# A change to a kernel

A Trainium2 kernel in raw Bass. Each change is traced through the code before it is run; then its result is given, and at the end why.

## The inputs

From the reference program:

~~~python
D_MODEL = 2048
BATCH = 1
SEQ = 256
DEPTH = 1
CTX_LEN = 256
GRID_W = 64
EPS = 1e-6
N_MOD = 6
CONV_DIM = 2048
CONV_WIDTH = 31
DN_HEADS = 16
DN_DK = 128
DN_DV = 128
DN_QK = DN_HEADS * DN_DK
DN_V = DN_HEADS * DN_DV
SHORT_CONV = 5
CHUNK = 64
PEER_HEADS = 8
PEER_KEYS = 128
PEER_EXPERTS = PEER_KEYS * PEER_KEYS
PEER_QDIM = 256
PEER_HALF = PEER_QDIM // 2
PEER_TOPK = 16
PEER_BLOCK = 128
COL_GLU = 2 * CONV_DIM
COL_QKV = 2 * DN_QK + DN_V
COL_Z = DN_V
COL_AB = 4 * DN_HEADS
COL_BR = 2 * D_MODEL
IN_COLS = COL_GLU + COL_QKV + COL_Z + COL_AB + COL_BR
BRANCH_WIDTH = 1024
N_BRANCH = 3
A_HEADS = 8
A_KEY = 128
A_VAL = BRANCH_WIDTH // A_HEADS
A_FDIM = A_HEADS * A_KEY
A_CHUNK = 64
B_HEADS = 8
B_HDIM = BRANCH_WIDTH // B_HEADS
B_CONV = 4
B_C = 8.0
C_HDIM = 64
C_HEADS = BRANCH_WIDTH // C_HDIM
C_GROUPS = 2
C_STATE = 128
C_CONV = 4
C_CHUNK = 128
C_CONV_DIM = BRANCH_WIDTH + 2 * C_GROUPS * C_STATE
IN_COLS_2 = sum(SPLITS)
_first_inputs = second_inputs
def setup_inputs(seed=0):
    out = dict(first_inputs(seed))
    for name, value in second_inputs(seed + 1).items():
        if name != "x":
            out[name + "_2"] = value
    return out
def setup_inputs(seed=0):
    import zlib
    import numpy as np
    out = dict(_drawn_inputs(seed))
    spreads = {}
    factors = {'conv_b': 3.73,
     'conv_ln_g': 2.973,
     'conv_ln_b': 5.666,
     'dn_norm_g': 3.004,
     'ssd_d_2': 28.961}
    for name, (base, spread) in spreads.items():
        noise = np.random.default_rng([zlib.crc32(name.encode()), seed]).standard_normal(out[name].shape)
        drawn = base * np.exp(spread * noise) if base else spread * noise
        out[name] = jnp.asarray(drawn.astype(out[name].dtype))
    for name, factor in factors.items():
        out[name] = (out[name] * factor).astype(out[name].dtype)
    return out
~~~

## The kernel

This version passes the check below. Parts that the changes do not touch are left out, as marked.

~~~python
import concourse.bass as bass
from concourse import mybir
from contextlib import ExitStack
P = 128
D = 2048
KT = D // P
L = 256
EPS = 1e-6
SLOTS = 4
HEADS = 16
SHORT = 5
WIDTH = 31
# ... lines 13 to 31 left out
def flat(ap):
    return ap.rearrange("p s c -> p (s c)")
# ... lines 34 to 37 left out
        sem = lambda name: ctx.enter_context(nc.semaphore(name))
        at = -(-nc.sbuf_base // 32) * 32
        self.arena = sb("arena", [P, 200, L])
        self.rounded = [nc.alloc_sbuf_tensor_at(f"rounded{q}", [P, 4, L], F32R, offset=at + q * 4 * L * 4)
                        for q in range(50)]
# ... lines 43 to 45 left out
        self.ident, self.ones = self.cst[:, 0:P], self.cst[:, P:2 * P]
# ... lines 47 to 49 left out
        self.eps, self.neg_a = sb("eps", [P, 2]), sb("neg_a", [P, 1])
        self.gst = sb("gst", [P, 4, 2])[:]
        self.norm_cols = sb("norm_cols", [P, 48])
        self.ps = [ctx.enter_context(nc.psum_tensor(f"bank{b}", [P, 512], F32)) for b in range(8)]
# ... lines 54 to 59 left out
        self.tile_done, self.tile_out = sem("tile_done"), sem("tile_out")
# ... lines 61 to 66 left out
        self.keys_in = sem("peer_keys_in")
# ... lines 68 to 71 left out
    def sem(self, stage, name):
        if stage not in self.stage_sems:
            taken = self.stage_sems[stage] = []
            def finish():
                self.nc.clear_and_free_semaphores(taken)
                self.nc.all_engine_barrier()
            stage.callback(finish)
        self.stage_sems[stage].append(self.nc.alloc_semaphore(name))
        return self.stage_sems[stage][-1]
    def t(self, slot, n):
        return self.arena[:, slot:slot + n, :]
    def r(self, slot, n):
        return self.rounded[slot // 4][:, slot % 4:slot % 4 + n, :]
# ... lines 85 to 92 left out
    def col(self, name):
        a, b = COL_AT[name]
        return self.cols[:, a:b]
# ... lines 96 to 108 left out
    s0, e0 = k.seq, k.evacs
# ... lines 110 to 183 left out
def split(k, name, src, hi, lo, slots=KT, saves=0):
    with ExitStack() as stage:
        high, low = k.sem(stage, f"{name}_high"), k.sem(stage, f"{name}_low")
        block = stage.enter_context(k.nc.Block())
        @block.scalar
        def _(act):
            if saves:
                act.wait_ge(k.saved, 16 * saves)
            for q in range(0, slots, 4):
                act.activation(k.r(hi + q, 4), k.t(src + q, 4), ACT.Copy).then_inc(high, 1)
        @block.vector
        def _(dve):
            for q in range(0, slots, 4):
                dve.wait_ge(high, q // 4 + 1)
                dve.tensor_tensor(k.r(lo + q, 4), k.t(src + q, 4), k.r(hi + q, 4), ALU.subtract).then_inc(low, 1)
# ... lines 199 to 228 left out
        sem = k.raw_loaded[r] if following is None else k.slot_loaded[r]
# ... lines 230 to 233 left out
    s, e0 = k.raws, k.evacs
# ... lines 235 to 301 left out
        sem = lambda n: k.sem(stage, n)
        cols_in, chunk_in = sem("cols_in"), [sem(f"mod_chunk_in{i}") for i in range(8)]
        silu_done, step, kept, turned, out_done = (sem(f"mod_{s}") for s in ("silu", "step", "kept", "turned", "out"))
# ... lines 305 to 379 left out
        sem = lambda s: k.sem(stage, f"{name}_{s}")
        squared, added, root, inverse, scaled, written = (sem(s) for s in (
            "squared", "added", "root", "inverse", "scaled", "written"))
# ... lines 383 to 416 left out
def grid_conv_side(k):
# ... lines 418 to 422 left out
    sums = [flat(k.t(176 + 2 * a, 2)) for a in range(2)]
# ... lines 424 to 444 left out
    def vector(dve):
# ... lines 446 to 452 left out
        def tap(pair, n, q, a):
# ... lines 454 to 459 left out
            else:
# ... lines 461 to 465 left out
                ins = dve.scalar_tensor_tensor(out=o, in0=i, scalar=w, in1=o, op0=ALU.mult, op1=ALU.add)
            ins.then_inc(step, 1)
        def add_row(g, first, p, j):
# ... lines 469 to 474 left out
            else:
# ... lines 476 to 478 left out
                ins = dve.scalar_tensor_tensor(out=(whole if kt == KT - 1 else sums)[a], in0=rows, scalar=s,
# ... lines 480 to 497 left out
def channel_norm(k, name, tile, tiles, per_sum, n, scale, bias, tmp0, before=None, after=None, beside=None):
    nc = k.nc
    tmp = lambda r: k.t(tmp0 + 2 * r, 2).rearrange("p s c -> p (s c)")[:, 0:n]
    sums = 4 // per_sum
    bank = (lambda r: k.ps[r]) if per_sum == 1 else (lambda r: k.ps[0])
    nafter = 2 if after is not None else 1
    with ExitStack() as stage:
        sem = lambda s: k.sem(stage, f"{name}_{s}")
        activated, squared, summed, root, inverse, scaled = (sem(s) for s in (
            "activated", "squared", "summed", "root", "inverse", "scaled"))
# ... lines 508 to 537 left out
        def _(act):
            with act.Fori(0, tiles // 4) as g:
# ... lines 540 to 542 left out
                for r in range(sums):
                    act.wait_ge(summed, g * sums + (r + 1))
                    act.activation(tmp(r), bank(r * per_sum)[:, 0:n], ACT.Sqrt, bias=bias,
                                   scale=scale).then_inc(root, 1)
                if beside is not None:
                    beside(act, g)
def short_conv(k, dve, step, freed, pairs, tmp):
    taps = [SHORT // 2] + [q for q in range(SHORT) if q != SHORT // 2]
    bufs = len(tmp)
    for p, pair in enumerate(pairs):
        for n, q in enumerate(taps):
            for b, (slot, width, w0, j) in enumerate(pair):
# ... lines 555 to 563 left out
                else:
# ... lines 565 to 567 left out
                    ins = dve.scalar_tensor_tensor(out=o[:, :, a:z], in0=x[:, :, a + s:z + s], scalar=w,
# ... lines 569 to 575 left out
def query_stage(k, w, hi, lo, w_next):
    nc = k.nc
    s, e0 = k.raws, k.evacs
# ... lines 579 to 582 left out
    square = lambda t: k.t(197 + t % 2, 1)[:, 0, :]
    tmp = (192, 174)
    with ExitStack() as stage:
        sem = lambda n: k.sem(stage, f"query_{n}")
        summed, meaned, centred, squared, added, step, silued = (sem(n) for n in (
# ... lines 588 to 622 left out
        def _(act):
            def high(j, q):
                if q == 0:
                    act.wait_ge(k.raw_loaded[j % 2], 16 * ((s + j) // 2) + 16)
                act.wait_ge(k.half_done, 2 * (s + j) + q - 1)
                act.activation(k.staged(0, q), k.raw(j % 2)[:, q * 1024:(q + 1) * 1024], ACT.Copy).then_inc(k.hi_done, 1)
# ... lines 629 to 659 left out
        def _(dve):
            def low(j, q):
                dve.wait_ge(k.hi_done, 2 * (s + j) + q + 1)
                dve.tensor_tensor(k.staged(1, q), k.raw(j % 2)[:, q * 1024:(q + 1) * 1024], k.staged(0, q),
                                  ALU.subtract).then_inc(k.lo_done, 1)
# ... lines 665 to 679 left out
def conv_stage(k, w, following3, scratch):
# ... lines 681 to 685 left out
    square = lambda n: k.t(184 + 2 * (n % 4), 2)
# ... lines 687 to 693 left out
    with ExitStack() as stage:
        sem = lambda n: k.sem(stage, f"conv_{n}")
        tile_ready, tile_kept, ln_root, ln_scaled_first, ln_scaled, ln_done, step, kept = (sem(n) for n in (
            "tile_ready", "tile_kept", "ln_root", "ln_inverse", "ln_scaled", "ln_done", "step", "kept"))
        wab_in, tri_in, product, a_step, v_step, turned, cums, sign_set, rows_turned, rows_kept = (sem(n) for n in (
            "wab_in", "tri_in", "product", "gate_act", "gate_dve", "turned", "cums", "sign_set", "rows_turned", "rows_kept"))
        sq_done, summed, root, inverse, norm_turned, norm_kept, norm_out, split_high, split_low = (sem(n) for n in (
# ... lines 701 to 761 left out
        def _(pe):
            def sums(first, last):
                for n in range(first, last):
                    pe.wait_ge(sq_done, n + 1)
                    wide = 4 if n < HEADS else 2
                    at = 4 * n if n < HEADS else 4 * HEADS + 2 * (n - HEADS)
                    sq = flat(square(n))
                    for c in range(wide):
                        mm = pe.matmul(k.ps[7][:, at + c:at + c + 1], sq[:, c * P:(c + 1) * P], k.ones[:, 0:1],
                                       start=True, stop=True)
                    mm.then_inc(summed, 1)
# ... lines 773 to 823 left out
        def _(act):
# ... lines 825 to 827 left out
            def keep(n):
                p, b = n // 2, n % 2
                slot, width, _w0, j = pairs[p][b]
                act.wait_ge(step, 10 * p + 9 + b)
                act.activation(k.t(slot + width * j, width), k.t(tmp[n % 4], width), ACT.Silu).then_inc(kept, 1)
            def squares(first, last):
                for n in range(first, last):
                    if n >= 4:
                        act.wait_ge(summed, n - 3)
                    if n >= 2 * K_FIRST:
                        act.wait_ge(kept, n - 2 * K_FIRST + 1)
                    if n < HEADS:
                        act.activation(square(n), k.t(80 + 2 * n, 2), ACT.Square).then_inc(sq_done, 1)
                    else:
                        act.activation(square(n)[:, 0:1, :], k.t(160 + n - HEADS, 1), ACT.Square).then_inc(sq_done, 1)
            act.activation(k.rstd[:, 0:L], k.ps[5][:, 0:L], ACT.Sqrt, bias=k.eps[:, 0:1], scale=1.0 / D).then_inc(ln_root, 1)
            for t in range(KT):
                act.wait_ge(ln_scaled, t + 1)
                act.activation(x(t), x(t), ACT.Silu, bias=k.col("ln_b")[:, t:t + 1],
                               scale=k.col("ln_g")[:, t:t + 1]).then_inc(ln_done, 1)
# ... lines 848 to 970 left out
def delta_prepare(k, w, hi, lo, slot_of, following3, scratch):
    nc = k.nc
    s, e0 = k.raws, k.evacs
# ... lines 974 to 979 left out
    turned = flat(k.t(184, 4))
# ... lines 981 to 993 left out
    with ExitStack() as stage:
        sem = lambda n: k.sem(stage, f"prep_{n}")
# ... lines 996 to 1003 left out
        def _(sp):
# ... lines 1005 to 1028 left out
            for j in range(tiles):
                for i in (2 * j - 5, 2 * j - 4):
# ... lines 1031 to 1037 left out
                    for h in at_half(i, 6):
                        sp.wait_ge(masked, h + 1)
                        sp.wait_ge(qg_done, h + 1)
                        sp.dma_start(scratch["aq"][h], aq[h % 2]).then_inc(aq_out[h % 2], 16)
# ... lines 1042 to 1052 left out
        def _(pe):
# ... lines 1054 to 1063 left out
            for i in range(halves):
                j, q = i // 2, i % 2
                if q == 0 and j >= 4:
                    pe.wait_ge(k.tile_out, e0 + j - 3)
# ... lines 1068 to 1079 left out
        def _(act):
            def high(j, q):
                if q == 0:
                    act.wait_ge(k.raw_loaded[j % 2], 16 * ((s + j) // 2) + 16)
                act.wait_ge(k.half_done, 2 * (s + j) + q - 1)
                act.activation(k.staged(0, q), k.raw(j % 2)[:, q * 1024:(q + 1) * 1024], ACT.Copy).then_inc(k.hi_done, 1)
            def evacuate(j):
                act.wait_ge(k.half_done, 2 * (s + j + 1))
                if j == 0:
                    act.wait_ge(k.spilled, 96)
                if j == 32:
# ... lines 1091 to 1097 stand in the diff
                    act.wait_ge(k.spilled, 96)
                if h >= 2:
# ... lines 1100 to 1105 left out
            def differences(h, d):
# ... lines 1107 to 1109 left out
                for c in range(CHUNKS):
                    ins = act.activation(e[h % 2][:, d, c, :], grow[h % 2][:, d, c, :], ACT.Relu,
                                         bias=percol(k.gsum, h, c, d), scale=-1.0)
                if d == 1:
                    ins.then_inc(relu_done, 1)
            def decays(h, d):
                act.wait_ge(relu_done, h + 1)
                for c in range(CHUNKS):
                    ins = act.activation(e[h % 2][:, d, c, :], e[h % 2][:, d, c, :], ACT.Exp,
                                         bias=lnbeta(h, c, d), scale=-1.0)
                if d == 1:
                    ins.then_inc(e_done, 1)
            for i in range(halves):
# ... lines 1123 to 1128 stand in the diff
                for h in at_half(i, 2):
                    row_exp(h)
# ... lines 1131 to 1140 left out
        def _(pool):
# ... lines 1142 to 1152 left out
            for n in range(4):
                clear(n)
                if n == 1:
                    for b in range(2):
                        pool.wait_ge(m_out[b], 16 * 8)
                        pool.wait_ge(attn_done, HEADS)
# ... lines 1159 to 1161 left out
        def _(dve):
            def low(j, q):
                dve.wait_ge(k.hi_done, 2 * (s + j) + q + 1)
                dve.tensor_tensor(k.staged(1, q), k.raw(j % 2)[:, q * 1024:(q + 1) * 1024], k.staged(0, q),
                                  ALU.subtract).then_inc(k.lo_done, 1)
            def differences(h):
# ... lines 1168 to 1170 left out
                for d in range(2):
                    ins = dve.tensor_tensor(e[h % 2][:, d], gsum4[:, :, d, h:h + 1].broadcast_to([P, CHUNKS, P]),
# ... lines 1173 to 1221 left out
            for i in range(halves):
                low(i // 2, i % 2)
# ... lines 1224 to 1239 left out
                        left[0] -= 1
            for _ in range(left[0]):
# ... lines 1242 to 1248 stand in the diff
    flat4 = lambda ap: ap.rearrange("p c t -> p (c t)")
    at = lambda slot, n: flat(k.t(slot, n))
    mat = both(at(16, 4))
    invt = [both(at(20 + 4 * b, 4)) for b in range(2)]
# ... lines 1253 to 1258 stand in the diff
    aq = [at(184 + 4 * b, 4) for b in range(2)]
    attn, qg = ([a[:, 512 * m:512 * m + 512].rearrange("p (d c t) -> p d c t", c=2, d=2) for a in aq] for m in range(2))
    pair = at(192, 2).rearrange("p (m d t) -> p m d t", m=2, d=2)
    state, vn = ([pair[:, m, d, :] for d in range(2)] for m in range(2))
# ... lines 1263 to 1271 stand in the diff
    percol = lambda ap, h, c, d: ap[:, 32 * c + 16 * d + h:32 * c + 16 * d + h + 1]
    quarter = lambda b: slice(32 * b, 32 * b + 32)
    LOW, HIGH = slice(0, 64), slice(64, 128)
    with ExitStack() as stage:
        sem = lambda n: k.sem(stage, f"dn_{n}")
        sem2 = lambda n: [sem(f"{n}{d}") for d in range(2)]
        zeroed, mat_in, y_in = (sem(n) for n in ("invt_zeroed", "matrix_in", "y_in"))
# ... lines 1279 to 1286 stand in the diff
        z5_kept, z6_kept, w_kept = (sem2(n) for n in ("z5_kept", "z6_kept", "w_kept"))
        new_ready, vn_done, snew_ready, s_done = (sem2(n) for n in ("new_ready", "vn_done", "snew_ready", "s_done"))
        block = stage.enter_context(nc.Block())
        @block.sync
        def _(sp):
            def matrix_in(n):
# ... lines 1293 to 1295 left out
                sp.dma_start(mat.rearrange("p d c t -> p (d c t)"), matrix_of(scratch["m"], n)).then_inc(mat_in, 16)
            def inverses_in(n):
# ... lines 1298 to 1300 left out
                for m, (dst, done) in enumerate(((turned, turned_in), (plain, plain_in))):
                    first = 4 * m * P + (n // 8) * 2 * P + (n % 8) * 4
                    src = bass.AP(scratch["inv"].tensor, first * 1024, [[32, P], [32 * 1024, 8], [1, 32]])
                    sp.dma_start(dst[n % 2].rearrange("p d c t -> p (d c) t"), src).then_inc(done[n % 2], 16)
            def values_in(n):
                if n >= 2:
                    sp.wait_ge(tr_ready, n - 1)
                sp.dma_start(flat4(vst[n % 2]), scratch["v"][:, 2 * n:2 * n + 2].rearrange("p s c -> p (s c)")).then_inc(v_in[n % 2], 16)
            def attention_in(n):
                if n >= 2:
                    sp.wait_ge(o_ready, n - 1)
                sp.dma_start(aq[n % 2], scratch["aq"][n]).then_inc(aq_in[n % 2], 16)
# ... lines 1313 to 1320 left out
            for n in range(1, HEADS):
# ... lines 1322 to 1328 left out
                if n == 1:
                    sp.dma_start(k.t(y_slot, 16), scratch["y"]).then_inc(y_in, 16)
        @block.gpsimd
        def _(pool):
# ... lines 1333 to 1336 left out
            for n in range(HEADS):
# ... lines 1338 to 1352 left out
                else:
                    for d in range(2):
                        pool.wait_ge(new_ready[d], 4 * (n - 1))
                    pool.wait_ge(w_ready, n - 1)
# ... lines 1357 to 1367 left out
                from_diagonal(r6, turned[n % 2], (1, 1, 0, 0), r6_set)
        @block.tensor
        def _(pe):
            def turn(n):
# ... lines 1372 to 1376 left out
                for c in range(CHUNKS):
                    pe.transpose(ahead(n, T0)[:, c, :], key(n)[:, c, :], k.ident[:])
                for c in range(CHUNKS):
                    mm = pe.transpose(ahead(n, T1)[:, c, :], vst[n % 2][:, c, :], k.ident[:])
                mm.then_inc(tr_ready, 1)
            def level(out, lhs, rhs, ready):
                for c in range(CHUNKS):
                    mm = pe.matmul(out[:, c, :], lhs[:, c, :], rhs[:, c, :], start=True, stop=True)
                mm.then_inc(ready, 1)
# ... lines 1386 to 1393 stand in the diff
                pe.wait_ge(x5_kept, n + 1)
                if n >= 1:
# ... lines 1396 to 1401 stand in the diff
                pe.wait_ge(d6_set, n + 1)
                pe.wait_ge(y5_kept, n + 1)
                pe.wait_ge(ksc_done, 2 * (n + 1))
                pe.wait_ge(kneg_done, 2 * (n + 1))
                level(ahead(n, X6), n6, d6, x6_ready)
# ... lines 1407 to 1418 stand in the diff
                                       stop=True)
                mm.then_inc(w_ready, 1)
            def new(h, s):
# ... lines 1422 to 1428 left out
                if s == 2:
                    pe.wait_ge(aq_in[h % 2], 16 * (h // 2 + 1))
                    if h > 0:
                        pe.wait_ge(o_kept, 2 * h)
                for d in range(2):
# ... lines 1434 to 1436 left out
                    mm = pe.matmul(bank(S[d])[:, 1, :], invt[h % 2][:, d, c, :], vtok[h % 2][:, c, :], start=True,
                                   stop=(s == 0))
                    if s > 0:
                        mm = pe.matmul(bank(S[d])[:, 1, :], wt[:, d, c, :], state[d], start=False, stop=True)
                    mm.then_inc(new_ready[d], 1)
                if s >= 2:
                    for d in range(2):
                        c = ORDER[d][s]
                        mm = pe.matmul(bank(O[c])[:, 0, :], state[d], qg[h % 2][:, d, c, :], start=(s == 2), stop=False)
                        if s == 2:
                            mm.then_inc(o_ready2[d], 1)
            def old(h, s):
                for d in range(2):
                    c = ORDER[d][s]
                    pe.wait_ge(vn_done[d], 4 * h + s + 1)
                    if s < 3:
                        pe.matmul(bank(S[d])[:, 2, :], ksc[h % 2][:, d, c, :], vn[d], start=True,
                                  stop=True).then_inc(snew_ready[d], 1)
                if s >= 2:
                    for d in range(2):
                        c = ORDER[d][s]
# ... lines 1458 to 1463 stand in the diff
            z5_(0)
            x6_(0)
            z6_(0)
            for h in range(HEADS):
                after = h + 1 < HEADS
# ... lines 1469 to 1471 left out
                if after:
                    x5_(h + 1)
                new(h, 1)
                if after:
                    turn(h + 1)
                old(h, 1)
                if after:
                    y5_(h + 1)
                new(h, 2)
                if after:
                    z5_(h + 1)
# ... lines 1483 to 1492 stand in the diff
                for d in range(2):
                    act.wait_ge(new_ready[d], 4 * h + s + 1)
                    act.copy(vn[d], bank(S[d])[:, 1, :]).then_inc(vn_done[d], 1)
            def values(n):
                act.wait_ge(tr_ready, n + 1)
# ... lines 1498 to 1500 left out
                act.copy(vtok[n % 2], ahead(n, T1)).then_inc(vtok_done, 1)
            def x5_out(n):
# ... lines 1503 to 1505 left out
                act.copy(x5, ahead(n, X5)).then_inc(x5_kept, 1)
            def x6_out(n):
# ... lines 1508 to 1510 left out
                act.copy(x6, ahead(n, X6)).then_inc(x6_kept, 1)
            def z5_out(n):
# ... lines 1513 to 1515 left out
                z = ahead(n, Z5)
                for b in (0, 2):
                    act.copy(invt[n % 2][quarter(b), 0, :, quarter(b + 1)], z[quarter(b), :, quarter(b + 1)])
                act.copy(r6[quarter(2), :, quarter(3)], z[quarter(2), :, quarter(3)]).then_inc(z5_kept[0], 1)
# ... lines 1520 to 1529 stand in the diff
            x6_out(0)
            z6_out(0)
# ... lines 1532 to 1551 stand in the diff
                dve.wait_ge(tr_ready, n + 1)
                for d in range(2):
                    dve.tensor_tensor(dst[:, d], ahead(n, T0), col(table, n, d), ALU.mult).then_inc(done, 1)
            def y5_out(n):
                dve.wait_ge(y5_ready, n + 1)
                dve.wait_ge(d6_set, n + 1)
                y = ahead(n, Y5)
                dve.tensor_copy(d6[quarter(1), :, quarter(0)], y[quarter(1), :, quarter(0)])
                dve.tensor_copy(d6[quarter(2), :, quarter(3)], y[quarter(2), :, quarter(3)]).then_inc(y5_kept, 1)
            def z5_out(n):
# ... lines 1562 to 1564 left out
                z = ahead(n, Z5)
# ... lines 1566 to 1568 left out
            def z6_out(n):
                dve.wait_ge(z6_ready, n + 1)
                dve.tensor_copy(invt[n % 2][HIGH, 1, :, LOW], ahead(n, Z6)[HIGH, :, LOW]).then_inc(z6_kept[1], 1)
            def w_kept_(h):
                dve.wait_ge(w_ready, h + 1)
                for d in range(2):
                    src = side(h, W0 + d)
# ... lines 1576 to 1581 left out
            def new_state(h, s):
                for d in range(2):
                    c = ORDER[d][s]
                    dve.wait_ge(snew_ready[d], 3 * h + s + 1)
                    if s == 0:
                        dve.tensor_copy(state[d], bank(S[d])[:, 2, :]).then_inc(s_done[d], 1)
                    else:
                        dve.wait_ge(s_done[d], 3 * h + s)
                        if s == 2:
                            dve.wait_ge(o_ready2[d], h + 1)
                        dve.scalar_tensor_tensor(out=state[d], in0=state[d], scalar=percol(k.etot, h, c, d),
                                                 in1=bank(S[d])[:, 2, :], op0=ALU.mult, op1=ALU.add).then_inc(s_done[d], 1)
# ... lines 1594 to 1600 stand in the diff
            scaled(0, kneg, k.negegc, kneg_done)
            y5_out(0)
            z5_out(0)
            z6_out(0)
            for h in range(HEADS):
# ... lines 1606 to 1629 stand in the diff
        block = stage.enter_context(k.nc.Block())
        @block.vector
# ... lines 1632 to 1634 left out
def output_stage(k, weights, o_hi, o_lo, br_slot, y_slot, x_slot, following3, x_saved):
    nc = k.nc
    s, e0 = k.raws, k.evacs
    tiles = 48
# ... lines 1639 to 1645 stand in the diff
        x_in, gated, merged, m_high, m_low, x_done, squared, spread, summed, root, inverted, row_ready, scaled, t_high, t_low = (
            sem(n) for n in ("x_in", "gated", "merged", "m_high", "m_low", "x_done", "squared", "prescaled", "summed", "root",
                             "inverted", "row_ready", "scaled", "t_high", "t_low"))
        block = stage.enter_context(nc.Block())
        @block.sync
        def _(sp):
            sp.dma_start(k.t(x_slot, 16), k.i["x"]).then_inc(x_in, 16)
            for j in range(2, tiles):
                sp.wait_ge(k.lo_done, 2 * (s + j - 2) + 2)
                sp.dma_start(k.raw(j % 2), w(j)).then_inc(k.raw_loaded[j % 2], 16)
                if j in (36, 38, 40, 42):
                    c = (j - 36) * 2
                    sp.wait_ge(x_done, KT)
# ... lines 1659 to 1665 stand in the diff
        @block.tensor
        def _(pe):
            def sums(m):
                pe.wait_ge(squared, m + 1)
                for tt in range(2):
                    mm = pe.matmul(k.ps[4 + tt][:, 0:1], tile(SQ, m % 4)[:, tt * P:(tt + 1) * P], k.ones[:, 0:1],
                                   start=(m == 0), stop=(m == KT - 1))
                mm.then_inc(summed, 1)
            def spread_row():
                pe.wait_ge(inverted, 1)
                for tt in range(2):
                    mm = pe.matmul(k.ps[6][:, tt * P:(tt + 1) * P], inverse[:, tt:tt + 1].broadcast_to([P, P]), k.ident[:],
                                   start=True, stop=True)
                mm.then_inc(row_ready, 1)
            for i in range(halves):
                j, q = i // 2, i % 2
                if i == 64:
                    sums(14)
                    sums(15)
                    spread_row()
                if q == 0 and j >= 4:
                    pe.wait_ge(k.tile_out, e0 + j - 3)
# ... lines 1688 to 1706 left out
        def _(act):
            def high(j, q):
                if q == 0:
                    act.wait_ge(k.raw_loaded[j % 2], 16 * ((s + j) // 2) + 16)
                act.wait_ge(k.half_done, 2 * (s + j) + q - 1)
                act.activation(k.staged(0, q), k.raw(j % 2)[:, q * 1024:(q + 1) * 1024], ACT.Copy).then_inc(k.hi_done, 1)
            def merged_high(m):
                act.wait_ge(merged, m + 1)
                act.activation(k.r(M_HI + m, 1), k.t(M_LO + m, 1), ACT.Copy).then_inc(m_high, 1)
            def square(m):
# ... lines 1717 to 1725 left out
            for i in range(halves):
# ... lines 1727 to 1733 left out
                if i == 65:
                    square(15)
                    for tt in range(2):
                        act.wait_ge(summed, KT)
                        act.activation(inverse[:, tt:tt + 1], k.ps[4 + tt][:, 0:1], ACT.Sqrt, bias=k.eps[:, 0:1],
                                       scale=1.0 / D).then_inc(root, 1)
                    prescale(15)
                    for m in range(KT):
                        act.wait_ge(scaled, m // 4 + 1)
                        act.activation(k.r(T_HI + m, 1)[:, 0, :], tile(T_LO, m), ACT.Identity,
                                       bias=k.mod_x[:, 48 + m:49 + m]).then_inc(t_high, 1)
# ... lines 1745 to 1748 left out
        def _(dve):
            def low(j, q):
                dve.wait_ge(k.hi_done, 2 * (s + j) + q + 1)
                dve.tensor_tensor(k.staged(1, q), k.raw(j % 2)[:, q * 1024:(q + 1) * 1024], k.staged(0, q),
                                  ALU.subtract).then_inc(k.lo_done, 1)
# ... lines 1754 to 1792 left out
def expert_input(k, u, hi, lo, q_slot, key_slot, score_slot, w_slot, acts_dram, v):
    nc = k.nc
    s, e0 = k.raws, k.evacs
# ... lines 1796 to 1809 left out
    with ExitStack() as stage:
        sem = lambda n: k.sem(stage, f"peer_{n}")
        scored, copied, step, tail, exp_done, turned, columns, hots, placed, hots_read, kept = (sem(n) for n in (
# ... lines 1813 to 1914 left out
        def _(act):
            def high(t0, g, r, q):
                if q == 0:
                    act.wait_ge(k.raw_loaded[r % 2], g * 32 + (16 * ((s + t0 + r) // 2) + 16))
                act.wait_ge(k.half_done, g * (2 * SLOTS) + (2 * (s + t0 + r) + q - 1))
                act.activation(k.staged(0, q), k.raw(r % 2)[:, q * 1024:(q + 1) * 1024], ACT.Copy).then_inc(k.hi_done, 1)
# ... lines 1921 to 1982 left out
        def _(dve):
            def low(t0, g, r, q):
                dve.wait_ge(k.hi_done, g * (2 * SLOTS) + (2 * (s + t0 + r) + q + 1))
                dve.tensor_tensor(k.staged(1, q), k.raw(r % 2)[:, q * 1024:(q + 1) * 1024], k.staged(0, q),
                                  ALU.subtract).then_inc(k.lo_done, 1)
            count = [0]
            def choose(n):
# ... lines 1990 to 2000 left out
                def after(ins, cost):
# ... lines 2002 to 2106 left out
def expert_output(k, v, act_slot, acts_dram, x_slot, gate, x_saved, following3, sum_slot, scaled_slot):
# ... lines 2108 to 2114 left out
    with ExitStack() as stage:
        added, weighted, a_high, a_low, x_in, kept, kept2, turned = (k.sem(stage, f"expert_{n}") for n in (
            "added", "acts_weighted", "acts_high", "acts_low", "x_in", "tokens0_kept", "tokens1_kept", "turned"))
        ytok = lambda tt: flat(k.t(act_slot + 8 * tt, 8))
        cols_set, squared, square_read, scaled_done = (k.sem(stage, f"expert_{n}") for n in (
# ... lines 2120 to 2123 left out
        square = lambda m: k.t(act_slot + 32 + m % 4, 1)[:, 0, :]
# ... lines 2125 to 2160 left out
        def _(pe):
# ... lines 2162 to 2175 left out
            def sums(m):
                if m == 0:
                    pe.wait_ge(kept2, 4)
                    pe.wait_ge(cols_set, 3)
                pe.wait_ge(squared, m + 1)
                for tt in range(2):
                    mm = pe.matmul(k.ps[6 + tt][:, 0:2], square(m)[:, tt * P:(tt + 1) * P], ones_gains[:, m, :],
                                   start=(m == 0), stop=(m == KT - 1))
                mm.then_inc(square_read, 1)
# ... lines 2185 to 2278 left out
F_AT, BX_AT, Q_AT, I_AT, XBC_AT, ZA_AT, BZ_AT, CZ_AT = 64, 72, 80, 88, 96, 108, 116, 124
GATE_AT = (64, 160, 132)
# ... lines 2281 to 2283 left out
def mixers(k, w, hi, lo, following3, sum_slot, hi_slot, lo_slot, x_saved):
    nc = k.nc
    s, e0 = k.raws, k.evacs
# ... lines 2287 to 2291 left out
    fs, t1s, keys, sums = F_AT, 148, 132, 140
    one = tile(172, 0)
# ... lines 2294 to 2330 left out
    with ExitStack() as stage:
        sem = lambda n: k.sem(stage, f"mix_{n}")
# ... lines 2333 to 2336 left out
        rgw_in, lam_a, lam_v, rg_conv, gated, sig, rg_a, rg_x, rg_r, rg_th, rg_root, rg_u, rg_h, rg_out = (sem(n) for n in (
            "rg_weights_in", "lam_act", "lam_dve", "rg_conv", "rg_gates_ready", "rg_sigmoids", "rg_act", "rg_x", "rg_r",
            "rg_th", "rg_root", "rg_u", "rg_h", "rg_out"))
        masks_in, turned, vtok_done, diff_done, e_done, qk_done, scored, masked, summed, off_ready, off_done, o_ready, o_done = (
            sem(n) for n in ("masks_in", "turned", "vtok_done", "diff_done", "e_done", "qk_done", "scored", "masked",
                             "summed", "off_ready", "off_done", "o_ready", "o_done"))
# ... lines 2343 to 2347 left out
        csquared, csummed, croot, cinverse, cdone, split_high, split_low, gate_done = (sem(n) for n in (
            "c_squared", "c_summed", "c_root", "c_inverse", "c_done", "split_high", "split_low", "gate_sigmoids"))
# ... lines 2350 to 2572 left out
        def _(act):
            def high(j, half):
                if half == 0:
                    act.wait_ge(k.raw_loaded[j % 2], 16 * ((s + j) // 2) + 16)
                act.wait_ge(k.half_done, 2 * (s + j) + half - 1)
                act.activation(k.staged(0, half), k.raw(j % 2)[:, half * 1024:(half + 1) * 1024], ACT.Copy).then_inc(k.hi_done, 1)
# ... lines 2579 to 2611 left out
            def sigmoids(p, b):
# ... lines 2613 to 2616 left out
                for m, (dst, bias) in enumerate(((rs, "ba"), (igs, "bx"))):
                    act.activation(tile(dst, h), k.ps[4 + 2 * (p % 2) + b][:, m * L:(m + 1) * L], ACT.Sigmoid,
                                   bias=k.col(bias)[:, h:h + 1]).then_inc(sig, 1)
# ... lines 2620 to 2630 left out
            def v_kept(first):
# ... lines 2632 to 2641 left out
            def o_kept(first):
# ... lines 2643 to 2750 left out
        def _(dve):
            def low(j, half):
                dve.wait_ge(k.hi_done, 2 * (s + j) + half + 1)
                dve.tensor_tensor(k.staged(1, half), k.raw(j % 2)[:, half * 1024:(half + 1) * 1024], k.staged(0, half),
                                  ALU.subtract).then_inc(k.lo_done, 1)
            def conv(src_slot, dst_slot, first, count, of, taps, bias, step, base):
                for n in range(W):
                    for b in range(count):
# ... lines 2759 to 2763 left out
                        else:
                            dve.wait_ge(step, base + count * (n - 1) + b + 1)
                            ins = dve.scalar_tensor_tensor(out=dst[:, n:L], in0=src[:, 0:L - n], scalar=wt,
# ... lines 2767 to 3037 left out
def branch_outputs(k, w, x_slot, x_saved, gain, out):
# ... lines 3039 to 3044 left out
    gate = lambda b, m: tile(GATE_AT[b], m)
    SQ = 48
    inverse = k.gst[:, 0, :]
    with ExitStack() as stage:
        sem = lambda n: k.sem(stage, f"final_{n}")
        x_in, gated, added, squared, prescaled, summed, root, inverted, row_ready, scaled, stored = (sem(n) for n in (
# ... lines 3051 to 3065 left out
        def _(pe):
            def sums(m):
                pe.wait_ge(squared, m + 1)
                for tt in range(2):
                    mm = pe.matmul(k.ps[4 + tt][:, 0:1], tile(SQ, m % 4)[:, tt * P:(tt + 1) * P], k.ones[:, 0:1],
                                   start=(m == 0), stop=(m == KT - 1))
                mm.then_inc(summed, 1)
# ... lines 3073 to 3096 left out
        def _(act):
            def high(j, q):
                if q == 0:
                    act.wait_ge(k.raw_loaded[j % 2], 16 * ((s + j) // 2) + 16)
                act.wait_ge(k.half_done, 2 * (s + j) + q - 1)
                act.activation(k.staged(0, q), k.raw(j % 2)[:, q * 1024:(q + 1) * 1024], ACT.Copy).then_inc(k.hi_done, 1)
            def square(m):
# ... lines 3104 to 3117 left out
            for tt in range(2):
                act.wait_ge(summed, KT)
                act.activation(inverse[:, tt:tt + 1], k.ps[4 + tt][:, 0:1], ACT.Sqrt, bias=k.eps[:, 0:1],
                               scale=1.0 / D).then_inc(root, 1)
# ... lines 3122 to 3124 left out
        def _(dve):
            def low(j, q):
                dve.wait_ge(k.hi_done, 2 * (s + j) + q + 1)
                dve.tensor_tensor(k.staged(1, q), k.raw(j % 2)[:, q * 1024:(q + 1) * 1024], k.staged(0, q),
                                  ALU.subtract).then_inc(k.lo_done, 1)
# ... lines 3130 to 3152 left out
            dve.wait_ge(root, 2)
            dve.reciprocal(inverse, inverse).then_inc(inverted, 1)
# ... lines 3155 to 3159 left out
def program(nc, inputs, out):
    with ExitStack() as ctx:
        k = Core(nc, ctx, inputs)
        i = inputs
        def one(slot, count):
            return lambda j: k.t(slot, count)[:, bass.ds(j, 1), :].rearrange("p s c -> p (s c)")
        def fixed(slot):
            return lambda kt: k.t(slot + kt, 1)[:, 0, :]
        def rounded(slot):
            return lambda kt: k.r(slot + kt, 1)[:, 0, :]
        x1_saved = nc.dram_tensor("x1_saved", (P, KT, L), F32).ap()
        x2_saved = nc.dram_tensor("x2_saved", (P, KT, L), F32).ap()
        acts_saved = nc.dram_tensor("acts_saved", (P, P, L), F32).ap()
        scratch = {n: nc.dram_tensor(f"delta_{n}", shape, F32).ap() for n, shape in (
            ("v", (P, 32, L)), ("y", (P, KT, L)), ("g", (P, P)), ("norm", (96, P)), ("m", (HEADS * HEAD_GAP,)), ("aq", (HEADS, P, 1024)),
            ("inv", (2 * HEADS * 32 * 1024,)))}
        def keep(slot, count, func=ACT.Copy):
# ... lines 3177 to 3189 left out
        split(k, "split_h", 32, 160, 176)
        linear3(k, "gate", w_in[0:16], 16, rounded(160), rounded(176), "scalar", keep(64, 16, ACT.Sigmoid),
                w_in[16:18], side={"sync": load_taps})
        linear3(k, "glu", w_in[16:32], 16, rounded(160), rounded(176), "vector",
                lambda dve, j, ps: dve.tensor_tensor(one(64, 16)(j), ps, one(64, 16)(j), ALU.mult),
                following=w_in[32:36])
        linear(k, "kv", w_in[32:64], 32, k.hx, 2 * L, "scalar",
               lambda act, j, ps: act.copy(k.t(80, 64)[:, bass.ds(j * 2, 2), :].rearrange("p s c -> p (s c)"), ps),
               side=grid_conv_side(k), following3=w_in[64:66])
        split(k, "split_q", 32, 64, 176)
        query_stage(k, w_in[64:80], rounded(64), rounded(176), i["w_conv_out"])
# ... lines 3201 to 3215 stand in the diff
        mixers(k, w2, rounded(32), rounded(48), wo2[0:2], 80, 32, 48, x2_saved)
        branch_outputs(k, wo2, 32, x2_saved, k.col("final_w"), out)
# ... lines 3218 to 3238 left out
def layouts(v):
# ... lines 3240 to 3243 left out
    z, ab, br = w_in[:, 10240:12288], w_in[:, 12288:12352], w_in[:, 12352:16448]
# ... lines 3245 to 3269 left out
def more_layouts(a, out):
# ... lines 3271 to 3278 left out
    q, f, i_, za, bx, bz, cz, xbc, dt, gates = np.split(
# ... lines 3280 to 3301 left out
~~~

## The check

Each version is built for the chip and then run in the instruction-level simulator with its race detector on. The run must end, and the outputs must be finite and agree with the reference within bounds. A version can fail by a data race, a semaphore race, a deadlock, NaN or inf, wrong values, a read of memory that it has not written, or a refusal by the build. The simulator fills memory that was never written with NaN and refuses most reads of bytes that still belong to an earlier tile.

## Change 1, to the kernel above

~~~diff
--- before.py
+++ after.py
@@ -1091,7 +1091,12 @@
                     for b in range(2):
                         act.wait_ge(m_out[b], 16 * HEADS // 2)
                         act.wait_ge(aq_out[b], 16 * HEADS // 2)
-                act.copy(k.t(slot_of(j), 1)[:, 0, :], k.ps[j % 4][:, 0:L]).then_inc(k.tile_out, 1)
+                act.activation(k.t(slot_of(j), 1)[:, 0, :], k.ps[j % 4][:, 0:L],
+                               ACT.Sigmoid if j >= 32 else ACT.Copy).then_inc(k.tile_out, 1)
+            def gates(q):
+                act.wait_ge(k.tile_out, e0 + 4 * q + 4)
+                x = k.t(slot_of(4 * q), 4)
+                act.activation(x, x, ACT.Sigmoid if q < 4 else ACT.Silu)
             def row_exp(h):
                 act.wait_ge(grow_in[h % 2], 16 * (h // 2 + 1))
                 if h == 0:
@@ -1123,6 +1128,8 @@
                 high(i // 2, i % 2)
                 if i % 2 and i > 1:
                     evacuate(i // 2 - 1)
+                if i % 2 == 0 and 64 < i < 82:
+                    gates(i // 2 - 33)
                 for d in range(2):
                     for h in at_half(i, 2 + d):
                         decays(h, d)
@@ -1242,7 +1249,7 @@
                 next(sub)
     k.raws += tiles
     k.evacs += tiles
-def delta_scan(k, y_slot, gate_slot, z_slot, br_slot, scratch):
+def delta_scan(k, y_slot, gate_slot, z_slot, hi_slot, lo_slot, scratch):
     nc = k.nc
     four = lambda ap: ap.rearrange("p (c t) -> p c t", t=P)
     both = lambda ap: ap.rearrange("p (d c t) -> p d c t", d=2, t=P)
@@ -1253,6 +1260,7 @@
     ksc = [both(at(28 + 4 * b, 4)) for b in range(2)]
     kneg, wt = both(at(36, 4)), both(at(40, 4))
     plain, turned = ([at(44 + 2 * m + b, 1).rearrange("p (d c t) -> p d c t", d=2, t=32) for b in range(2)] for m in range(2))
+    USES = 10
     n5, n6, d5, r5, d6, r6, x5, x6 = (four(at(144 + 2 * m, 2)) for m in range(8))
     vtok = [four(at(176 + 2 * b, 2)) for b in range(2)]
     vst = [four(at(180 + 2 * b, 2)) for b in range(2)]
@@ -1263,9 +1271,12 @@
     key = lambda h: four(flat(k.t(80 + 2 * h, 2)))
     bank = lambda b: four(k.ps[b][:])
     S, O = (0, 1), (2, 3)
-    W0, W1, X5, T0, T1, Y5, Z5, X6, Z6 = range(9)
+    o = lambda h: k.t(lo_slot + h, 1)[:, 0, :]
+    square, root = k.t(194, 1)[:, 0, :], k.t(195, 1)[:, 0, :]
+    W0, W1, X5, T0, T1, Y5, Z5, X6, N, Z6 = range(10)
+    sums = lambda h: k.ps[4 + (USES * (h + 1) + (N if h + 1 < HEADS else W0)) % 4][:, 0:L]
     def side(n, use):
-        return bank(4 + (9 * n + use) % 4)
+        return bank(4 + (USES * n + use) % 4)
     def ahead(n, use):
         return side(n - 1, use)
     col = lambda ap, h, d: ap.rearrange("p (c d h) -> p c d h", c=CHUNKS, d=2)[:, :, d, h:h + 1].broadcast_to([P, CHUNKS, P])
@@ -1279,8 +1290,10 @@
         v_in, aq_in, plain_in, turned_in = (sem2(n) for n in ("v_in", "attn_in", "inverse_in", "inverse_turned_in"))
         n5_set, n6_set, d5_set, r5_set, d6_set, r6_set, invt_set = (sem(n) for n in (
             "n5_set", "n6_set", "d5_set", "r5_set", "d6_set", "r6_set", "invt_set"))
-        tr_ready, ksc_done, kneg_done, vtok_done, w_ready, o_ready, o_kept, gate_done, gated = (sem(n) for n in (
-            "turned", "k_scaled", "k_negated", "v_kept", "w_ready", "o_ready", "o_kept", "gates_done", "gated"))
+        tr_ready, ksc_done, kneg_done, vtok_done, w_ready, o_ready, o_kept, gated = (sem(n) for n in (
+            "turned", "k_scaled", "k_negated", "v_kept", "w_ready", "o_ready", "o_kept", "gated"))
+        squared, summed, rooted, inverted, o_gated, normed, o_high, o_low = (sem(n) for n in (
+            "o_squared", "o_summed", "o_root", "o_root_inverted", "o_gated", "o_normed", "o_high", "o_low"))
         o_ready2 = sem2("o_state_read")
         x5_ready, x5_kept, y5_ready, y5_kept, z5_ready, x6_ready, x6_kept, z6_ready = (sem(n) for n in (
             "x5_ready", "x5_kept", "y5_ready", "y5_kept", "z5_ready", "x6_ready", "x6_kept", "z6_ready"))
@@ -1386,8 +1399,10 @@
             def x5_(n):
                 pe.wait_ge(n5_set, n + 1)
                 pe.wait_ge(d5_set, n + 1)
-                if n >= 1:
-                    pe.wait_ge(x6_kept, n)
+                if n >= 3:
+                    pe.wait_ge(rooted, n - 2)
+                elif n >= 1:
+                    pe.wait_ge(vtok_done, n)
                 level(ahead(n, X5), n5, d5, x5_ready)
             def y5_(n):
                 pe.wait_ge(r5_set, n + 1)
@@ -1396,6 +1411,7 @@
                     pe.wait_ge(w_kept[1], n)
                 level(ahead(n, Y5), r5, x5, y5_ready)
             def z5_(n):
+                pe.wait_ge(x5_kept, n + 1)
                 level(ahead(n, Z5), x5, r5, z5_ready)
             def x6_(n):
                 pe.wait_ge(n6_set, n + 1)
@@ -1407,12 +1423,12 @@
             def z6_(n):
                 pe.wait_ge(r6_set, n + 1)
                 pe.wait_ge(x6_kept, n + 1)
-                pe.wait_ge(vtok_done, n + 1)
+                pe.wait_ge(y5_kept, n + 1)
                 for d in range(2):
                     pe.wait_ge(z5_kept[d], n + 1)
                 level(ahead(n, Z6), x6, r6, z6_ready)
             def w_(h):
-                pe.wait_ge(y5_kept, h + 1)
+                pe.wait_ge(x6_kept, h + 1)
                 for d in range(2):
                     for c in ORDER[d][1:]:
                         mm = pe.matmul(side(h, W0 + d)[:, c, :], kneg[:, d, c, :], invt[h % 2][:, d, c, :], start=True,
@@ -1458,6 +1474,13 @@
                         mm = pe.matmul(bank(O[c])[:, 0, :], vn[d], attn[h % 2][:, d, c, :], start=False, stop=(s == 3))
                     if s == 3:
                         mm.then_inc(o_ready, 1)
+            def norm_sums(h):
+                pe.wait_ge(squared, h + 1)
+                if h + 2 < HEADS:
+                    pe.wait_ge(vtok_done, h + 3)
+                if h == HEADS - 1:
+                    pe.wait_ge(rooted, h)
+                pe.matmul(sums(h), k.ones[:], square, start=True, stop=True).then_inc(summed, 1)
             x5_(0)
             turn(0)
             y5_(0)
@@ -1483,10 +1506,13 @@
                 old(h, 2)
                 if after:
                     x6_(h + 1)
+                if h > 0:
+                    norm_sums(h - 1)
                 new(h, 3)
                 if after:
                     z6_(h + 1)
                 old(h, 3)
+            norm_sums(HEADS - 1)
         @block.scalar
         def _(act):
             def vnew(h, s):
@@ -1520,10 +1546,19 @@
             def z6_out(n):
                 act.wait_ge(z6_ready, n + 1)
                 act.copy(invt[n % 2][LOW, 0, :, HIGH], ahead(n, Z6)[LOW, :, HIGH]).then_inc(z6_kept[0], 1)
-            def gates(n):
-                slot, func = ((gate_slot, ACT.Sigmoid), (z_slot, ACT.Silu), (br_slot, ACT.Sigmoid))[n // 4]
-                x = k.t(slot + 4 * (n % 4), 4)
-                act.activation(x, x, func).then_inc(gate_done, 1)
+            def squares(h):
+                act.wait_ge(o_kept, 2 * (h + 1))
+                if h > 0:
+                    act.wait_ge(summed, h)
+                act.activation(square, o(h), ACT.Square).then_inc(squared, 1)
+            def roots(h):
+                act.wait_ge(summed, h + 1)
+                if h > 0:
+                    act.wait_ge(normed, h)
+                act.activation(root, sums(h), ACT.Sqrt, bias=k.eps[:, 0:1], scale=1.0 / P).then_inc(rooted, 1)
+            def high(h):
+                act.wait_ge(normed, h + 1)
+                act.activation(k.r(hi_slot + h, 1)[:, 0, :], o(h), ACT.Copy).then_inc(o_high, 1)
             x5_out(0)
             values(0)
             z5_out(0)
@@ -1532,20 +1567,28 @@
             for h in range(HEADS):
                 n = h + 1
                 vnew(h, 0)
+                if h > 0:
+                    squares(h - 1)
                 if n < HEADS:
                     x5_out(n)
                 vnew(h, 1)
                 if n < HEADS:
                     values(n)
-                if h < 12:
-                    gates(h)
+                if h > 1:
+                    high(h - 2)
                 vnew(h, 2)
                 if n < HEADS:
                     z5_out(n)
                     x6_out(n)
+                if h > 0:
+                    roots(h - 1)
                 vnew(h, 3)
                 if n < HEADS:
                     z6_out(n)
+            squares(HEADS - 1)
+            high(HEADS - 2)
+            roots(HEADS - 1)
+            high(HEADS - 1)
         @block.vector
         def _(dve):
             def scaled(n, dst, table, done):
@@ -1594,7 +1637,22 @@
             def outputs(h):
                 dve.wait_ge(o_ready, h + 1)
                 for c in range(2):
-                    dve.tensor_copy(k.t(160 + h, 1)[:, 0, c * P:(c + 1) * P], bank(O[c])[:, 0, :]).then_inc(o_kept, 1)
+                    dve.tensor_copy(o(h)[:, c * P:(c + 1) * P], bank(O[c])[:, 0, :]).then_inc(o_kept, 1)
+            def inverse(h):
+                dve.wait_ge(rooted, h + 1)
+                dve.reciprocal(root, root).then_inc(inverted, 1)
+            def gate(h):
+                dve.wait_ge(squared, h + 1)
+                dve.scalar_tensor_tensor(out=o(h), in0=o(h), scalar=k.col("dn_g"), in1=k.t(z_slot + h, 1)[:, 0, :],
+                                         op0=ALU.mult, op1=ALU.mult).then_inc(o_gated, 1)
+            def normalize(h):
+                dve.wait_ge(inverted, h + 1)
+                dve.wait_ge(o_gated, h + 1)
+                dve.tensor_tensor(o(h), o(h), root, ALU.mult).then_inc(normed, 1)
+            def low(h):
+                dve.wait_ge(o_high, h + 1)
+                dve.tensor_tensor(k.r(lo_slot + h, 1)[:, 0, :], o(h), k.r(hi_slot + h, 1)[:, 0, :],
+                                  ALU.subtract).then_inc(o_low, 1)
             for b in range(2):
                 dve.memset(invt[b].rearrange("p d c t -> p (d c t)"), 0.0).then_inc(zeroed, 1)
             scaled(0, ksc[0], k.kdec, ksc_done)
@@ -1606,24 +1664,37 @@
                 n = h + 1
                 w_kept_(h)
                 new_state(h, 0)
+                if h > 1:
+                    normalize(h - 2)
+                if h > 0:
+                    gate(h - 1)
                 if n < HEADS:
                     scaled(n, ksc[n % 2], k.kdec, ksc_done)
                 new_state(h, 1)
                 if n < HEADS:
                     y5_out(n)
                     scaled(n, kneg, k.negegc, kneg_done)
+                if h > 1:
+                    low(h - 2)
                 new_state(h, 2)
                 if n < HEADS:
                     z5_out(n)
                     z6_out(n)
                 outputs(h)
-                if 5 <= h < 9:
-                    q = h - 5
+                if h > 0:
+                    inverse(h - 1)
+                if 1 <= h < 5:
+                    q = h - 1
                     if q == 0:
                         dve.wait_ge(y_in, 16)
-                    dve.wait_ge(gate_done, q + 1)
                     dve.tensor_tensor(k.t(y_slot + 4 * q, 4), k.t(y_slot + 4 * q, 4), k.t(gate_slot + 4 * q, 4),
                                       ALU.mult).then_inc(gated, 1)
+            normalize(HEADS - 2)
+            gate(HEADS - 1)
+            low(HEADS - 2)
+            inverse(HEADS - 1)
+            normalize(HEADS - 1)
+            low(HEADS - 1)
 def elementwise(k, name, ops):
     with ExitStack() as stage:
         finished = k.sem(stage, f"{name}_finished")
@@ -1639,7 +1710,7 @@
     halves = 2 * tiles
     w = lambda j: weights[j // 16][j % 16]
     tile = lambda slot, j: k.t(slot + j, 1)[:, 0, :]
-    M_HI, M_LO, X1, T_HI, T_LO, SQ, Q = 80, 64, 96, 32, 48, 112, 64
+    M_HI, M_LO, X1, T_HI, T_LO, SQ, Q, KEYS = 96, 64, 80, 32, 48, 112, 64, 104
     inverse = k.gst[:, 0, :]
     with ExitStack() as stage:
         sem = lambda n: k.sem(stage, f"outs_{n}")
@@ -1659,7 +1730,7 @@
                     sp.dma_start(x_saved[:, c:c + 4], k.t(X1 + c, 4)).then_inc(k.saved, 16)
                 if j == 43:
                     sp.wait_ge(k.half_done, 2 * (s + 32))
-                    sp.dma_start(flat(k.t(80, 8)), k.i["peer_keys"]).then_inc(k.keys_in, 16)
+                    sp.dma_start(flat(k.t(KEYS, 8)), k.i["peer_keys"]).then_inc(k.keys_in, 16)
                     sp.dma_start(k.iota, k.i["cst"][:, 256 + 16 * P:256 + 17 * P]).then_inc(k.keys_in, 16)
             load_next(k, sp, None, following3, s + tiles)
             sp.wait_ge(k.saved, 64)
@@ -3201,15 +3272,10 @@
         conv_stage(k, i["w_conv_out"], w_in[80:82], scratch)
         delta_prepare(k, w_in[80:128], rounded(48), rounded(32), lambda j: 112 + j if j < 32 else 32 + j, i["w_dn_out"],
                       scratch)
-        delta_scan(k, 48, 112, 128, 64, scratch)
-        o, z, br = one(160, 16), one(128, 16), one(64, 16)
-        channel_norm(k, "onorm", o, 16, 1, L, 1.0 / P, k.eps[:, 0:1], 16,
-                     after=lambda dve, j: dve.scalar_tensor_tensor(
-                         out=o(j), in0=o(j), scalar=k.col("dn_g"), in1=z(j), op0=ALU.mult, op1=ALU.mult))
-        split(k, "split_o", 160, 176, 160)
+        delta_scan(k, 48, 112, 128, 80, 160, scratch)
         u, v = i["peer_u"], i["peer_v"]
-        output_stage(k, (i["w_dn_out"], i["w_out"], i["peer_w_q"]), 176, 160, 64, 48, 32, u[0:2], x1_saved)
-        expert_input(k, u, rounded(32), rounded(48), 64, 80, 176, 64, acts_saved, v)
+        output_stage(k, (i["w_dn_out"], i["w_out"], i["peer_w_q"]), 80, 160, 64, 48, 32, u[0:2], x1_saved)
+        expert_input(k, u, rounded(32), rounded(48), 64, 104, 176, 64, acts_saved, v)
         w2 = i["w_in_2"]
         expert_output(k, v, 64, acts_saved, 32, k.mod_x[:, 80:96], x1_saved, w2[0:2], 80, 48)
         wo2 = i["w_out_2"]
~~~

### Trace

1. Inventory, in the diff's order.
- delta_prepare `evacuate`: copy becomes Sigmoid for j >= 32 (slots 64-79). New `gates(q)` works in place on slots 112-143, called at even i from 66 to 80.
- delta_scan signature: `br_slot` out, `hi_slot`=80 and `lo_slot`=160 in.
- `USES`=10 with a new use N=8 and Z6=9. `o` is slots 160-175, `square` 194, `root` 195, and `sums` lies in banks 4-7.
- Semaphores: `gate_done` out, eight in.
- PE waits change in x5_, z5_, z6_, w_; `norm_sums` is added.
- ACT: `squares`, `roots`, `high` replace `gates`.
- DVE: `inverse`, `gate`, `normalize`, `low`; the y gating moves to h 1-4.
- output_stage: M_HI 96, X1 80, KEYS 104.
- program: the onorm and split_o stages go; slot arguments change.

2. Gates. At i=66, q=0: `act.wait_ge(k.tile_out, e0 + 4 * q + 4)`. `evacuate(i // 2 - 1)` at i=65 made tile 31, so all 32 tiles are issued; the wait covers the same-engine read. At i=80, q=7 waits e0+32. q 0-3 cover 112-127 (Sigmoid) and q 4-7 cover 128-143 (Silu); tiles 32-47 get Sigmoid in slots 64-79. That is the old table of functions exactly. The wait involves only ACT's earlier work, so no cycle arises. Later ACT increments and the end of the block put the results before delta_scan.

3. Bank map. 10n mod 4 is 0 or 2. Even h: W0 4, W1 5, X5 6, T0 7, T1 4, Y5 5, Z5 6, X6 7, N 4, Z6 5. Odd h: W0 6, W1 7, X5 4, T0 5, T1 6, Y5 7, Z5 4, X6 5, N 6, Z6 7. Head 0 uses side(-1): X5 4, T0 5, T1 6, Y5 7, Z5 4, X6 5, Z6 7. Each use must wait for the readers of the use four places earlier.

4. Does each reuse have its wait?
- X5 follows N: head n in iteration n-1 needs the root of head n-3; `rooted, n - 2` is that.
- For n=1 and 2 no N precedes, and T1 is the prior user: `vtok_done, n`.
- Z5 follows X5: `x5_kept, n + 1`.
- X6 follows T0: `ksc_done` and `kneg_done`.
- N follows T1: norm_sums(h-1) in iteration h waits `vtok_done` h+2, the copy of head h+1.
- Z6 follows Y5: `y5_kept`.
- W0 follows Z5: z6_ took both `z5_kept` waits earlier on PE. W1 follows X6: `x6_kept`.
- Y5 follows W1: `w_kept[1], n`.
- T0 still follows Z6 and T1 still follows W0, as the old nine-use rotation also placed them; turn's own waits are left out. The state chain helps: new(h,1) reads `state`, which DVE writes after w_kept_(h).

5. Tail. sums(14) is N of side 15: (150+8)%4=2, bank 6, which W0 of head 15 also used. No vtok wait runs there, yet PE has passed new(15,1) and old(15,2), whose states follow w_kept_(15) in DVE's program order, so W0 has been read. sums(15) is side(16,W0), bank 4. Its last user is sums(13), and `rooted, h` with h=15 means roots(14) is done, past roots(13).

6. Removed waits. z6_ lost `vtok_done`; could new(0,0) or new(1,0) read `vtok` early? norm_sums does not run in iteration 0. However `values(n)` precedes `x6_out(n)` on ACT, and z6_ waits `x6_kept, n + 1`. The Trainium skill's PSUM page calls the ScalarE queue strict FIFO, and the kernel's z5_out already hangs two copies on one last increment. The vtok copy is therefore behind that wait. w_ lost `y5_kept`, now waited in z6_. x5_ lost only a bank wait.

7. New buffers. The other slot ranges named in the scan are 16-47, 48-63 (y), keys 80-111, 112-143, 144-159, 160-175, 176-183, 184-191, 192-193. Slots 194 and 195 are free.
- `square`: squares(h) waits `summed, h`, so norm_sums(h-1) has read it; the matmul waits `squared`.
- `root`: roots(h) waits `normed, h`; the reciprocal waits `rooted`, the product waits `inverted`.
- `o`: squares waits 2(h+1) of `o_kept`; gate waits `squared`; normalize waits `o_gated`; high waits `normed`; low waits `o_high` before overwriting in place. Each DVE read-after-write crosses a semaphore, as the VectorE page requires.

8. hi slots over keys. high(h) writes 80+h, inside key(h//2). high(0) is issued in iteration 2, after values(2) waited `tr_ready` 3. At h=13, slot 93 is key(6), turned long before. The printed reader of `key` is turn alone, so these writes are ordered.

9. Progress, iteration h=2. PE x5_(3) needs rooted 1: roots(0) ran in ACT iteration 1, needing summed 1 from PE iteration 1. DVE normalize(0) needs inverse(0) from the end of DVE iteration 1. gate(1) needs squares(1), after vnew(2,0), needing o_kept 4. high(0) follows normalize(0); low(0) follows high(0), which sits behind values(3), whose turn PE issues before old(2,1). roots(1) needs normed 1 and summed 2. No cycle. Tail: squares(15), high(14), roots(15), high(15) against normalize(14), gate(15), low(14), inverse(15), normalize(15), low(15): each wait names an earlier link.

10. y moved to h=1: `y_in` comes from SP at n==1, behind lines left out. Printed waits there, such as `o_ready, n - 1`, concern earlier heads; nothing printed makes SP depend on DVE's end of h=1.

11. Values. Squares are taken before gating; ones sums over partitions, 1/P and eps match the removed stage. g*z then 1/rms equals the old product up to rounding. Fp32 matmul writes 256 columns in one bank; ACT and DVE operands are legal. Eight semaphores replace one.

12. output_stage. o_hi is 80-95, so M_HI moves to 96-111. X1 on 80-95 belongs to later tiles; its evacuation lines are left out. KEYS 104-111 load at j=43 after `k.half_done, 2 * (s + 32)`, so PE has finished M_HI, and X1 is untouched while being saved. expert_input receives 104; its other slots are left out, so a clash there cannot be read.

13. Weighing. No fault follows from printed lines. The riskiest new access is norm_sums writing a rotating bank, closed by `pe.wait_ge(vtok_done, h + 3)` before it and `pe.wait_ge(rooted, n - 2)` after it. Remaining doubt is the unseen slots of expert_input. The version is expected to pass.

Verdict before the run: it passes the check (chance of passing: 79 in 100).

### Result

The version passed the check. It also gave the right result on a Trainium2 chip.

## Why change 1 passed

A near version deadlocked:

~~~text
DeadlockException: Deadlock detected!
simulate(): machine quiescent with 31 timeline(s) still parked — deadlock:
  core 0 I-11039: parked on SemWait { wait: SyncWait { sync_type: semaphore, id: 138, ant_name: Some("dn_n5_set"), wait_mode: sem_ge_imm, wait_value: Some(4), wait_reg: None }, receive_overhead_ns: 0 }
  core 0 I-11281: parked on SemWait { wait: SyncWait { sync_type: semaphore, id: 163, ant_name: Some("dn_x5_ready"), wait_mode: sem_ge_imm, wait_value: Some(3), wait_reg: None }, receive_overhead_ns: 35 }
[cut]
~~~

From that version to this one:

~~~diff
--- before.py
+++ after.py
@@ -1400,6 +1400,8 @@
                 pe.wait_ge(n5_set, n + 1)
                 pe.wait_ge(d5_set, n + 1)
-                if n >= 2:
-                    pe.wait_ge(rooted, n - 1)
+                if n >= 3:
+                    pe.wait_ge(rooted, n - 2)
+                elif n >= 1:
+                    pe.wait_ge(vtok_done, n)
                 level(ahead(n, X5), n5, d5, x5_ready)
             def y5_(n):
~~~

The risk is PE blocking itself on a value that ACT can give only later. `x5_(n)` runs in PE iteration n-1. Its bank was last used by `sums(n-3)`, since 10(n-1)+2-4 = 10(n-2)+8, so `pe.wait_ge(rooted, n - 2)` is exactly enough. For n = 1 and 2 the previous user is T1, and `pe.wait_ge(vtok_done, n)` covers its read.

The near version asked for `rooted, n - 1` from n = 2. In iteration 1, `x5_(2)` then waits for `roots(0)`. ACT issues `roots(0)` in the same iteration, but after `x5_out(2)`, which needs the third `x5_ready` that only the blocked `x5_(2)` gives. `roots(0)` also needs `norm_sums(0)`, later on PE. The cycle is closed.

The message shows a wait for `dn_x5_ready` at 3, so `x5_(2)` had not finished. `x5_out(2)` would wait for that value, but its wait line is left out, and the message does not name the engine. The timeline at `dn_n5_set` 4 is probably a consequence; the printed lines do not place it. The rooted wait is not in the shown part.

Here `x5_(3)` needs `roots(0)`, issued one iteration earlier. The rule comes from the code: each engine takes its stream in order, so a wait must name work that the other engine can finish without this instruction.

The trace in hindsight. Step 9 decided it: "PE x5_(3) needs rooted 1: roots(0) ran in ACT iteration 1", a full iteration ahead; step 4 shows that the smaller count still protects the bank. 

Steps 4, 10 and 12 rested partly on left-out lines (turn's waits, SP's matrix and inverse waits, expert_input's slots), and each said so. The result settles them for this build: the pass rules out a slot clash at 104-111 that alters results, and a cycle through `y_in`; the chip run also gave the right values.

To carry over. When a rotating PSUM bank gets a reuse wait, compute which earlier use held that bank, then check that the other engine can reach that increment before any of its own waits on the instruction being held. A count one too high can deadlock although it looks safer.
